# A change to a kernel

A Trainium2 kernel in Tile. Each change is traced through the code before it is run; then its result is given, and at the end why.

## The inputs

From the reference program:

~~~python
D_MODEL = 1024
BATCH = 1
SEQ = 1024
DEPTH = 1
DEC_BATCH = 8
DEC_SEQ = 1
PAST_LEN = 8192
PAGE_SIZE = 128
S5_WIDTH = D_MODEL // 2
S5_GROUP = 16
S5_GROUPS = S5_WIDTH // S5_GROUP
S5_STATE = 64
DT_MIN = 1e-3
DT_MAX = 1e-1
RWKV_HEAD = 64
RWKV_WIDTH = D_MODEL // 2
RWKV_HEADS = RWKV_WIDTH // RWKV_HEAD
W_LORA = 64
A_LORA = 64
G_LORA = 128
N_SHIFT = 3 * RWKV_WIDTH + W_LORA + A_LORA + G_LORA
RWKV_SPLITS = (RWKV_WIDTH, 2 * RWKV_WIDTH, 3 * RWKV_WIDTH, 3 * RWKV_WIDTH + W_LORA, 3 * RWKV_WIDTH + W_LORA + A_LORA)
N_IN = S5_WIDTH + N_SHIFT + 2 * D_MODEL
D_FF = 128 * ((8 * D_MODEL // 3 + 127) // 128)
N_MOD = 9
NORM_EPS = 1e-6
GN_EPS = 64e-5
kernel_name = 'hybrid_s5_rwkv7_macaron_adaln_step'
_first_inputs = setup_inputs
_narrow_inputs = setup_inputs
~~~

The reference program's inputs, by name, type and shape:

~~~text
x_prompt: float32 [1, 1024, 1024]
x_sample: float32 [8, 1, 1024]
c_prompt: float32 [1, 1024]
c_sample: float32 [8, 1024]
state_s5_re: float32 [8, 32, 64]
state_s5_im: float32 [8, 32, 64]
state_wkv: float32 [8, 8, 64, 64]
state_shift: float32 [8, 1792]
w_ada: float32 [1024, 9216]
b_ada: float32 [9216]
g_ffn1: float32 [1024]
g_mix: float32 [1024]
g_ffn2: float32 [1024]
g_final: float32 [1024]
ffn1_w1: float32 [1024, 2816]
ffn1_w3: float32 [1024, 2816]
ffn1_w2: float32 [2816, 1024]
ffn2_w1: float32 [1024, 2816]
ffn2_w3: float32 [1024, 2816]
ffn2_w2: float32 [2816, 1024]
w_in: float32 [1024, 4352]
mu_shift: float32 [1792]
s5_lam_re: float32 [32, 64]
s5_lam_im: float32 [32, 64]
s5_log_dt: float32 [32]
s5_b_re: float32 [32, 64, 16]
s5_b_im: float32 [32, 64, 16]
s5_c_re: float32 [32, 16, 64]
s5_c_im: float32 [32, 16, 64]
s5_d: float32 [512]
s5_glu_v: float32 [512, 1024]
s5_glu_g: float32 [512, 1024]
rwkv_w0: float32 [512]
rwkv_w2: float32 [64, 512]
rwkv_a0: float32 [512]
rwkv_a2: float32 [64, 512]
rwkv_g2: float32 [128, 512]
rwkv_k_k: float32 [512]
rwkv_k_a: float32 [512]
rwkv_r_k: float32 [8, 64]
rwkv_ln_w: float32 [512]
rwkv_ln_b: float32 [512]
rwkv_proj: float32 [512, 1024]
w_out: float32 [1024, 1024]
~~~

## The kernel

This version passes the check below. Parts that the changes do not touch are left out, as marked.

~~~python
import math
from contextlib import ExitStack
from itertools import cycle
import numpy as np
import concourse.bacc as bacc
import concourse.bass as bass
import concourse.tile as tile
from concourse import mybir
from concourse.bass_utils import run_bass_kernel_spmd
F32 = mybir.dt.float32
F32R = mybir.dt.float32r
I32 = mybir.dt.int32
U32 = mybir.dt.uint32
AF = mybir.ActivationFunctionType
ALU = mybir.AluOpType
AX = mybir.AxisListType
PSUM = bass.MemoryType.PSUM
DRAM = bass.MemoryType.DRAM
P = 128
D = 1024
KD = D // P
NP = 1024
NB = 8
T = NP + NB
CH = T // 3
LP = NP - 2 * CH
FF = 2816
NF = FF // P
NORM_EPS = 1e-6
GN_EPS = 64e-5
HS = (slice(0, 64), slice(64, 128))
CF = (("ident", P), ("ones", P), ("bones", P), ("su", 64), ("ui", 64), ("up", P), ("i64", 64))
CF_W = sum(w for _, w in CF)
def host_consts():
# ... lines 35 to 49 left out
    return np.ascontiguousarray(cf)
def cs(c):
    return slice(c * CH, (c + 1) * CH)
class Net:
    def __init__(self, tc, ins, outs, ctx):
        self.tc = tc
        self.nc = tc.nc
        self.i = ins
        self.o = outs
        self.io = {**ins, **outs}
        self.ctx = ctx
        self.n = 0
        self.gates = {}
        self.a = {}
    def nm(self, s):
        self.n += 1
        return f"{s}_{self.n}"
    def pool(self, ctx, name, bufs=1, space=None, side=None):
        kw = dict(name=name, bufs=bufs)
        if space is not None:
            kw["space"] = space
        if space is not DRAM:
            kw["reuse_waits"] = "tile"
        if side is not None:
            kw["side"] = side
        return ctx.enter_context(self.tc.tile_pool(**kw))
    def t(self, pool, shape, tag, dt=F32, bufs=None):
        kw = {} if bufs is None else {"bufs": bufs}
        return pool.tile(list(shape), dt, name=self.nm(tag), tag=tag, **kw)
# ... lines 79 to 97 left out
    def split(self, hi, lo, src):
        nc = self.nc
        nc.scalar.copy(hi, src)
        nc.vector.tensor_sub(lo, src, hi.bitcast(F32))
    def wload(self, *srcs, pool=None):
        nc = self.nc
        wp, (nr, nw) = pool or self.wp
# ... lines 105 to 115 left out
    def wcols(self, w, j, n=P):
        return self.wload(w[:, j * n:(j + 1) * n].rearrange("(k p) f -> p k f", p=P))
    def dense(self, terms, c, cols=None):
        nc = self.nc
        cols = cs(c) if cols is None else cols
        n = cols.stop - cols.start
        pt = self.t(self.pp, [P, n], next(self.banks))
        last = len(terms) - 1
        for q, (wh, wl, xh, xl) in enumerate(terms):
            nc.tensor.matmul(pt, wh, xh[:, cols], start=q == 0, stop=False)
            nc.tensor.matmul(pt, wh, xl[:, cols], start=False, stop=False)
            nc.tensor.matmul(pt, wl, xh[:, cols], start=False, stop=q == last)
        return pt
    def tr(self, out, in_):
        k = in_.shape[0]
        self.nc.tensor.transpose(out, in_, self.ident[:k, :k])
# ... lines 132 to 144 left out
        pt = self.t(self.pp, [P, KD, 9], "mm")
# ... lines 146 to 149 left out
        pt = self.t(self.pp, [P, 104], "mm")
# ... lines 151 to 161 left out
        pt = self.t(self.pp, [P, 512], "ada")
# ... lines 163 to 181 left out
    def norm_params(self, q, ks):
        nc = self.nc
        a = self.a[q]
        n = ks.stop - ks.start
        sc = self.mod[:, 24 * q + 8 + ks.start:24 * q + 8 + ks.stop, :]
        nc.vector.scalar_tensor_tensor(
            a[:, ks, :], sc, 1.0, self.gn[:, 8 * q + ks.start:8 * q + ks.stop].unsqueeze(2).to_broadcast([P, n, 9]),
            op0=ALU.add, op1=ALU.mult)
    def gate_params(self, q, mul):
        nc = self.nc
        if q not in self.gates:
            g = self.gates[q] = self.t(self.cp, [P, 8, 9], f"modG{q}")
            nc.vector.tensor_scalar(g, self.mod[:, 24 * q + 16:24 * q + 24, :], mul, None, op0=ALU.mult)
        return self.gates[q]
    def rsqrt(self, pt, scale, eps_col, pool, floor=None, n=CH, m=P, tmp=None):
        nc = self.nc
        sfx = "" if n == CH else str(n)
# ... lines 199 to 220 left out
        pt = self.t(self.pp, [P, CH], tag)
# ... lines 222 to 247 left out
    def norm_steps(self, h, q, pool, params=True):
        self.a[q] = self.t(self.cp, [P, 8, 9], f"modA{q}")
        if params:
            self.norm_params(q, slice(0, 8))
        rs = {}
        def scale(c, tag):
            rs[c] = self.rstd_chunk(h, c, pool, tag)
        return scale, lambda c, xh, xl: self.norm_apply(h, q, c, rs.pop(c), xh, xl, pool)
    def resid(self, h, hin, pt, g, d, c):
        nc = self.nc
        np_ = LP if c == 2 else CH
        c0 = c * CH
        nc.vector.scalar_tensor_tensor(
            h[d][:, c0:c0 + np_], pt[:, :np_], g[:, d, 0:1], hin[d][:, c0:c0 + np_],
            op0=ALU.mult, op1=ALU.add)
        if c == 2:
            tm = self.t(self.cp, [P, NB], "resid_s", bufs=4)
            nc.vector.tensor_mul(tm, pt[:, LP:], g[:, d, 1:9])
            nc.vector.tensor_add(h[d][:, NP:], tm, hin[d][:, NP:])
    def ffn(self, h, q, w1, w3, w2, xh, xl, gp, groups, hooks=None, wp2=None, wide=None):
        nc = self.nc
        def hidden(a1, a3, gh, gl, c):
            p1 = self.dense([(a1[0][:, k], a1[1][:, k], xh[k], xl[k]) for k in range(KD)], c)
            p3 = self.dense([(a3[0][:, k], a3[1][:, k], xh[k], xl[k]) for k in range(KD)], c)
            s = self.t(gp, [P, CH], "silu", bufs=2)
            nc.scalar.activation(s, p1, AF.Silu)
            nc.vector.tensor_mul(s, s, p3)
            self.split(gh[:, cs(c)], gl[:, cs(c)], s)
            if hooks is not None:
                next(hooks, None)
        def out(b, gt, c):
            g = self.gate_params(q, 0.5)
            for d in range(KD):
                ds_ = slice(d * P, (d + 1) * P)
                p2 = self.dense([(b[e][0][:, ds_], b[e][1][:, ds_], *gt[e]) for e in range(len(gt))], c)
                self.resid(h, h, p2, g, d, c)
        tiles = lambda: [self.t(gp, [P, T], tg, F32R, bufs=3) for tg in ("gh", "gl")]
        load2 = lambda fs: [self.wload(w2[f * P:(f + 1) * P, :], pool=wp2) for f in fs]
        for fs in groups:
            aw, gt, b = {}, {}, None
            for step in wide or ("H.0", "H.1", "O0", "O1", "O2"):
                if callable(step):
                    step()
                elif step[0] == "O":
                    b = b or load2(fs)
                    out(b, [gt[e] for e in range(len(fs))], int(step[1]))
                else:
                    cc, e = step[1:].split(".")
                    for e in (range(len(fs)) if e == "*" else (int(e),)):
                        if e not in aw:
                            aw[e] = self.wcols(w1, fs[e]), self.wcols(w3, fs[e])
                            gt[e] = tiles()
                        for c in (range(3) if cc == "" else (int(cc),)):
                            hidden(*aw[e], *gt[e], c)
# ... lines 302 to 393 left out
    def cmul(self, ore, oim, are, aim, bre, bim, t1, eng=None):
        e = eng or self.nc.vector
        e.tensor_mul(ore, are, bre)
        e.tensor_mul(t1, aim, bim)
        e.tensor_sub(ore, ore, t1)
        e.tensor_mul(oim, are, bim)
        e.tensor_mul(t1, aim, bre)
        e.tensor_add(oim, oim, t1)
# ... lines 402 to 417 left out
        pt = self.t(self.pp, [P, 3, 16], "ada")
# ... lines 419 to 530 left out
    def s5_quarter(self, qd, X, Xs, us, Z, h0, zs, dbc, pool, tag):
# ... lines 532 to 553 left out
        S = self.t(pool, [P, 4, 2, 144], "q_S")
        for gp in range(4):
# ... lines 556 to 561 left out
        R = self.t(pool, [P, 4, 2, P], "q_R")
# ... lines 563 to 571 left out
        for gp in range(4):
# ... lines 573 to 575 left out
        H = self.t(pool, [P, 4, 2, P + 1], "q_H")
# ... lines 577 to 621 left out
    def s5_mix(self, X, usT, zout, pool, tag="mm"):
        nc, v, i = self.nc, self.nc.vector, self.i
        self.s5_fin = self.t(pool, [P, 2, 16], "s5_fin", bufs=1)
        self.s5_xs = self.t(pool, [P, 2, NB, 16], "s5_xs", bufs=1)
        dbc = self.t(pool, [P, 512], "s5_dbc", bufs=1)
        nc.scalar.dma_start(dbc, i["s5_d"].rearrange("(o c) -> o c", o=1).to_broadcast([P, 512]))
        h0 = self.t(pool, [P, 2, NB, 16], "s5_h0", bufs=1)
        for z, nm in enumerate(("state_s5_re", "state_s5_im")):
            hr = self.t(pool, [P, P], "s5_hr", bufs=1)
            nc.scalar.dma_start(hr, i[nm].rearrange("b (gp g2) n -> (b gp) (g2 n)", g2=2))
            pt = self.t(self.pp, [P, P], tag)
            self.tr(pt, hr)
            v.tensor_copy(h0[:, z].rearrange("p b g -> p (b g)"), pt)
        Xs = self.t(pool, [16, 8, 8, 16], "s5_Xs", bufs=1)
        nc.gpsimd.memset(Xs, 0.0)
        us2 = self.t(pool, [P, 4, 16], "s5_us2", bufs=1)
        v.memset(us2, 0.0)
        pt = self.t(self.pp, [NB, 512], tag)
        for ct in range(4):
            self.tr(pt[:, ct * P:(ct + 1) * P], usT[:, ct, :])
        us = self.t(pool, [16, 2, 512], "s5_us", bufs=1)
        v.tensor_copy(us[0:NB, 0, :], pt)
        v.tensor_copy(us2[:, :, 8:16], usT)
        pt = self.t(self.pp, [16, 512], tag)
        for ct in range(4):
            self.tr(pt[:, ct * P:(ct + 1) * P], us2[:, ct, :])
        v.tensor_copy(us[:, 1, :], pt)
        zs = self.t(pool, [NB, 512], "s5_zs", bufs=1)
        Z = self.t(pool, [P, 8, 512], "s5_Z", bufs=1)
        for qd in range(4):
            self.s5_quarter(qd, X, Xs, us, Z, h0, zs, dbc, pool, tag)
        for ct in range(4):
            z = self.t(pool, [P, T], "s5_z", bufs=1)
            for hf in range(2):
                pt = self.t(self.pp, [P, 4, P], tag)
                for q in range(4):
                    self.tr(pt[:, q, :], Z[:, hf * 4 + q, ct * P:(ct + 1) * P])
                nc.scalar.copy(z[:, 0:NP].rearrange("p (q t) -> p t q", t=8)[:, hf * 4:hf * 4 + 4, :], pt)
            pt = self.t(self.pp, [P, NB], tag)
            self.tr(pt, zs[:, ct * P:(ct + 1) * P])
            v.tensor_copy(z[:, NP:], pt)
            zout(ct, z)
        for z, (a, b) in enumerate((("s5_re_prompt", "s5_re_sample"), ("s5_im_prompt", "s5_im_sample"))):
            pt = self.t(self.pp, [P, 2, P], tag)
            self.tr(pt[:16, 0, :], self.s5_fin[:, z, :])
            self.tr(pt[:, 1, :], self.s5_xs[:, z].rearrange("p b g -> p (b g)"))
            so = self.t(pool, [P, 2, P], "s5_so", bufs=1)
            v.tensor_copy(so[:16, 0, :], pt[:16, 0, :])
            v.tensor_copy(so[:, 1, :], pt[:, 1, :])
            nc.sync.dma_start(self.o[a].rearrange("o (gp g2) n -> (o gp) (g2 n)", g2=2), so[:16, 0, :])
            nc.sync.dma_start(self.o[b].rearrange("b (gp g2) n -> (b gp) (g2 n)", g2=2), so[:, 1, :])
    def rw_init(self, rows, keep, tag):
        nc, v, i = self.nc, self.nc.vector, self.i
        for q, nm in enumerate(("rwkv_w0", "rwkv_a0", "rwkv_k_k", "rwkv_k_a", "rwkv_ln_w", "rwkv_ln_b")):
            nc.sync.dma_start(rows[4 * q:4 * q + 4, :], i[nm].rearrange("(p c) -> p c", c=P))
        nc.sync.dma_start(rows[24:28, :], i["rwkv_r_k"].rearrange("(p h) c -> p (h c)", h=2))
        pt = self.t(self.pp, [P, 28], tag)
        self.tr(pt, rows)
        vec = self.t(keep, [P, 32], "rw_vec")
        v.tensor_copy(vec[:, 0:28], pt)
        v.tensor_scalar(vec[:, 28:32], vec[:, 12:16], -1.0, 1.0, op0=ALU.mult, op1=ALU.add)
        self.rv = {n: vec[:, 4 * q:4 * q + 4] for q, n in
                   enumerate(("w0", "a0", "kk", "ka", "lnw", "lnb", "rk", "ka1"))}
        wa2 = self.t(keep, [P, 2, 512], "rw_wa2")
        nc.gpsimd.memset(wa2, 0.0)
        nc.sync.dma_start(wa2[0:64, 0, :], i["rwkv_w2"])
        nc.sync.dma_start(wa2[64:128, 1, :], i["rwkv_a2"])
        g2 = self.t(keep, [P, 512], "rw_g2")
        nc.sync.dma_start(g2, i["rwkv_g2"])
        self.wa2, self.g2w = wa2, g2
    def rw_clear(self, pool):
        nc = self.nc
        zero = self.t(pool, [64, 4, 64], "kf", bufs=2)
        nc.gpsimd.memset(zero, 0.0)
        for tri in self.sInv:
            for x in tri[1:]:
                for h in range(2):
                    nc.sync.dma_start(self.inv_half(x, h), zero)
    def rw_lora(self, wad, gd):
        nc = self.nc
        nc.scalar.activation(wad[0:64, :], wad[0:64, :], AF.Tanh)
        nc.scalar.activation(gd, gd, AF.Sigmoid)
        self.wad, self.sgd = wad, gd
    @staticmethod
    def inv_half(x, h):
        return x.rearrange("(j h r) -> j h r", j=4, h=2)[:, h, 0:4096].rearrange("j (p c) -> p j c", c=64)
    @staticmethod
    def inv_diag(x):
        return x.rearrange("(q r) -> q r", r=1040)[:, 0:1024].rearrange("q (t s) -> q t s", s=64)[:, :, 0:16]
# ... lines 711 to 713 left out
        nc.scalar.activation(sw, sw, AF.Tanh, scale=0.5 * math.exp(-0.5))
# ... lines 715 to 726 left out
    def rw_part(n):
        pp, qd = divmod(n, 8)
        return slice(128 * qd, 128 * qd + 128), [(2 * pp + a, slice(128 * a, 128 * a + 128)) for a in range(2)]
    def rw_prep(self, n, pool):
# ... lines 731 to 733 left out
        new = lambda tag, bufs=1: self.t(pool, [P, 256], tag, bufs=bufs)
# ... lines 735 to 737 left out
        pt = self.t(self.pp, [P, 2, 256], "sv")
# ... lines 739 to 749 left out
        c3 = lambda x: x.rearrange("p (c t) -> p c t", t=64)
        def scan(dst):
            def f(e, r):
                v.memset(dst[:, :, 0:1], 1.0)
                v.tensor_mul(dst[:, :, 1:65], c3(e), c3(r))
                for c in range(4):
                    v.tensor_tensor_scan(dst[:, c, 1:65], dst[:, c, 1:65], zero, 1.0, op0=ALU.mult, op1=ALU.add)
            return f
# ... lines 758 to 771 left out
    def rw_solve(self, n, q, pool):
        nc, v, gp = self.nc, self.nc.vector, self.nc.gpsimd
        qd = n % 8
        tok, pairs = self.rw_part(n)
        opp = HS[::-1]
# ... lines 777 to 780 left out
        R = self.t(pool, [P, 4, 2, 64], "R", bufs=2)
        W = self.t(pool, [P, 4, 2, 2, 64], "W", bufs=3)
# ... lines 783 to 806 left out
        for h, (hs, op, pm) in enumerate(zip(HS, opp, pms)):
            nc.scalar.copy(At[hs], pm[hs, :, 0])
            v.tensor_mul(W[op, :, 0, h], pm[op, :, 0], mk(self.k["su"][op], 64))
            v.tensor_mul(W[:, :, 1, h], pm[:, :, 1], mk(self.k["ui"], P))
        Au = []
        sA, sX, sY = self.sInv[n % 2]
        for h, hs in enumerate(HS):
            nc.sync.dma_start(self.inv_half(sA, h), At[hs])
        qa = self.t(pool, [32, 16, 16], "qa")
# ... lines 816 to 828 left out
        X, Y = (self.t(pool, [P, 4, 64], tag, bufs=2) for tag in ("Xs", "Ys"))
        for z, (dr, t) in enumerate(((sX, X), (sY, Y))):
            nc.sync.dma_start(self.inv_diag(dr), qx[:, z])
            for h, hs in enumerate(HS):
                nc.sync.dma_start(t[hs], self.inv_half(dr, h))
        for z in range(2):
            au = self.t(pool, [P, 4, 64], f"Au{z}")
            gp.tensor_mul(au, At, mk(self.k["up"][:, 64 * z:64 * z + 64], P))
            Au.append(au)
        return dict(W=W, rs=rs, bk=bk, Au=Au, X=X, Y=Y, r=r, dT=dT)
    def rw_quad(self, n, q, sv, pool):
        nc, v = self.nc, self.nc.vector
        tok, pairs = self.rw_part(n)
        opp = HS[::-1]
        vv = self.t(pool, [P, 256], "vq", bufs=2)
        for p, ts in pairs:
            nc.sync.dma_start(vv[:, ts], self.mix_src(p, 2, tok))
        vx = self.t(pool, [P, 5, 64], "vx", bufs=2)
        nc.gpsimd.memset(vx[HS[0], 0], 0.0)
        nc.gpsimd.memset(vx[HS[1], 4], 0.0)
        vxf = vx.rearrange("p c t -> p (c t)")
        for p, ts in pairs:
            nc.sync.dma_start(vxf[HS[0], 64 + ts.start:64 + ts.stop], self.mix_src(p, 2, tok)[HS[0]])
            nc.sync.dma_start(vxf[HS[1], ts], self.mix_src(p, 2, tok)[HS[1]])
        pk = self.t(self.pp, [P, 4, P], "qd")
        for j in range(4):
            self.tr(pk[:, j], sv["bk"][:, j])
        WS = self.t(pool, [P, 4, P], "WS", bufs=2)
        nc.scalar.copy(WS, pk)
        pv = self.t(self.pp, [P, 4, P], "qd")
        for j in range(4):
            self.tr(pv[:, j], vxf[:, 64 * j:64 * j + P])
        SUV = self.t(pool, [P, 4, 2, 2, 64], "SUV", bufs=2)
        for h, (hs, op) in enumerate(zip(HS, opp)):
            nc.scalar.copy(SUV[op, :, h], pv[op, :, hs].unsqueeze(2).to_broadcast([64, 4, 2, 64]))
        rk = self.t(pool, [P, 256], "rk")
        for p, ts in pairs:
            v.scalar_tensor_tensor(rk[:, ts], sv["r"][:, ts], self.rv["rk"][:, p:p + 1], q["kp"][:, ts],
                                   op0=ALU.mult, op1=ALU.mult)
        pb = self.t(self.pp, [P, 256], "qd")
        nc.tensor.matmul(pb, self.k["bones"], rk, start=True, stop=True)
        bon = self.t(pool, [P, 256], "bon", bufs=2)
        v.tensor_mul(bon, pb, vv)
        X, Y = sv["X"], sv["Y"]
        i64 = self.k["i64"].unsqueeze(1).to_broadcast([P, 4, 64])
        def prod(l, r, to=HS):
            pt = self.t(self.pp, [P, 4, 64], "qd")
            for j in range(4):
                for hs, t in zip(HS, to):
                    nc.tensor.matmul(pt[t, j], l[hs, j], r[hs, j], start=True, stop=True)
            return pt
        for z in range(2):
            Pm = self.t(pool, [P, 4, 64], "Pm")
            v.tensor_add(Pm, prod(sv["Au"][z], X), i64)
            if z == 0:
                X2 = self.t(pool, [P, 4, 64], "X2")
                nc.scalar.copy(X2, prod(Y, Pm))
                X = X2
            Y2 = self.t(pool, [P, 4, 64], f"Y{z}", bufs=1 + z)
            nc.scalar.copy(Y2, prod(Pm, Y, opp if z else HS))
            Y = Y2
        return dict(W=sv["W"], WS=WS, rs=sv["rs"], Y=Y, SUV=SUV, dT=sv["dT"], bon=bon)
    def rw_chain(self, m, nxt, pool):
        nc, v = self.nc, self.nc.vector
        py = self.t(self.pp, [P, 2, 4, 64], "y")
        pc = self.t(self.pp, [P, 4, 2, 64], "ch")
        mm = nc.tensor.matmul
        SUV, W, WS, Y, rs = (m[x] for x in ("SUV", "W", "WS", "Y", "rs"))
        hh = list(zip(range(2), HS, HS[::-1]))
        for c in range(2):
            px, pu, ps = (pc[:, (3 * c + k) % 4] for k in range(3))
            js = ((0, c), (1, 2 + c))
            both = lambda x: x.rearrange("p (a c) t -> p c a t", a=2)[:, c]
            for a, j in js:
                for h, hs, op in hh:
                    mm(px[op, a], W[:, j, 0, h], SUV[:, j, h, 0], start=True, stop=True)
            x0 = self.t(pool, [P, 2, 64], "x0", bufs=2)
            nc.scalar.copy(x0, px)
            for a, j in js:
                for h, hs, op in hh:
                    mm(pu[hs, a], Y[op, j], x0[op, a], start=True, stop=True)
            v.tensor_copy(both(SUV[HS[0], :, 0, 1]), pu[HS[0]])
            nc.scalar.copy(both(SUV[HS[1], :, 1, 1]), pu[HS[1]])
            for a, j in js:
                for h, hs, op in hh:
                    mm(ps[hs, a], WS[:, j, hs], SUV[:, j, h, 1], start=True, stop=True)
            for a, j in js:
                for h, hs, op in hh:
                    dst = SUV[hs, j + 1, h, 0] if c == 0 else nxt(a, h, hs)
                    v.scalar_tensor_tensor(dst, SUV[hs, j, h, 0], m["dT"][hs, a, c:c + 1], ps[hs, a],
                                           op0=ALU.mult, op1=ALU.add)
            for a, j in js:
                for h, hs, op in hh:
                    mm(py[hs, 0, j], W[:, j, 1, h], SUV[:, j, h, 1], start=True, stop=False)
                for h, hs, op in hh:
                    mm(py[hs, 0, j], rs[hs, j], SUV[hs, j, h, 0], start=False, stop=True)
        return py
    def rw_tail(self, n, py, bon, pool):
# ... lines 927 to 938 left out
        v.tensor_mul(y, y, bc(self.rsqrt(s2, 1.0 / 64, 1, pool, n=4)))
        pt, pg = (py[:, z].rearrange("p j t -> p (j t)") for z in (1, 0))
        for j in range(4):
            for hs in HS:
                nc.tensor.matmul(py[hs, 1, j], y[hs, j], self.ident[hs, hs], start=True, stop=True)
        o = self.t(pool, [P, 256], "t_o", bufs=2)
        for p, ts in pairs:
            v.tensor_scalar(o[:, ts], pt[:, ts], self.rv["lnw"][:, p:p + 1], self.rv["lnb"][:, p:p + 1],
                            op0=ALU.mult, op1=ALU.add)
        v.tensor_add(o, o, bon)
        for p, ts in pairs:
            nc.tensor.matmul(pg[:, ts], self.g2w[:, p * P:(p + 1) * P], self.sgd[:, tok], start=True, stop=True)
        v.tensor_mul(o, o, pg)
        for p, ts in pairs:
            nc.sync.dma_start(self.sO[p][:, tok], o[:, ts])
    def rw_run(self, pool):
        nc, v = self.nc, self.nc.vector
        q, sv, mq = {}, {}, {}
        def quad(n):
            mq[n] = self.rw_quad(n, q.pop(n), sv.pop(n), pool)
            if n % 8 == 0:
                for h, hs in enumerate(HS):
                    for a in range(2):
                        v.memset(mq[n]["SUV"][hs, 2 * a, h, 0], 0.0)
        for s in range(-5, 16):
            if s + 1 == 0:
                quad(0)
            if s >= 0:
                if s < 15:
                    quad(s + 1)
                if s % 8 < 7:
                    nxt = lambda a, h, hs: mq[s + 1]["SUV"][hs, 2 * a, h, 0]
                else:
                    so = self.t(pool, [P, 2, 64], "So", bufs=2)
                    nxt = lambda a, h, hs: so[hs, a]
                py = self.rw_chain(mq[s], nxt, pool)
                last = mq[s]["dT"][:, :, 2:3]
                self.rw_tail(s, py, mq.pop(s)["bon"], pool)
                if s % 8 == 7:
                    v.tensor_mul(so, so, last.to_broadcast([P, 2, 64]))
                    pt = self.t(self.pp, [P, 2, 64], "ch")
                    for hs in HS:
                        for a in range(2):
                            nc.tensor.matmul(pt[hs, a], so[hs, a], self.ident[hs, hs], start=True, stop=True)
                    so = self.t(pool, [P, 2, 64], "So", bufs=2)
                    v.tensor_copy(so, pt)
                    for a, (p, _) in enumerate(self.rw_part(s)[1]):
                        nc.sync.dma_start(self.o["wkv_prompt"][0, 2 * p:2 * p + 2].rearrange("h i j -> (h i) j"), so[:, a])
            if 0 <= s + 3 < 16:
                sv[s + 3] = self.rw_solve(s + 3, q[s + 3], pool)
            if s + 5 < 16:
                q[s + 5] = self.rw_prep(s + 5, pool)
    def rw_sample_vectors(self, pool, tag="sv"):
        nc, v = self.nc, self.nc.vector
        smp = slice(NP, T)
# ... lines 994 to 999 left out
        for w, dst in enumerate((r, kf, vv)):
# ... lines 1001 to 1003 left out
        pt = ps([P, 2, 4, NB])
# ... lines 1005 to 1032 left out
    def rw_sample(self, pool, keep, tag="mm"):
# ... lines 1034 to 1041 left out
        S = []
# ... lines 1043 to 1054 left out
        for ib in range(2):
# ... lines 1056 to 1067 left out
            v.tensor_add(si, si, x)
            for ih, hs in enumerate(HS):
                c0 = 2048 * ih + 1024 * ib
                nc.sync.dma_start(st("wkv_sample")[:, c0:c0 + 1024], si[hs].rearrange("p i j -> p (i j)"))
            v.tensor_mul(x, si, row(4))
            v.reduce_sum(yr[:, i16], x, axis=AX.X)
        sy = self.sS.rearrange("r c -> (r c)")[0:4096].rearrange("(r c) -> r c", c=64)
        for ih, hs in enumerate(HS):
            nc.sync.dma_start(sy[:, 32 * ih:32 * ih + 32], yr[hs])
        yo = self.t(pool, [32, P], "smo", bufs=1)
        nc.sync.dma_start(yo, sy.rearrange("(r h) c -> r (h c)", h=2))
        pt = ps([P, 32])
# ... lines 1080 to 1083 left out
        pt = ps([P, NB, 4])
        nc.tensor.matmul(fl(pt), self.k["bones"], fl(tmp), start=True, stop=True)
        v.tensor_mul(bon, pt, vv)
        pt = ps([P, NB, 4])
        nc.tensor.matmul(fl(pt), self.k["bones"], fl(y), start=True, stop=True)
        v.scalar_tensor_tensor(y, pt, -1.0 / 64, y, op0=ALU.mult, op1=ALU.add)
        v.tensor_mul(tmp, y, y)
        pt = ps([P, 32])
# ... lines 1092 to 1096 left out
        pt = ps([P, 4, NB])
# ... lines 1098 to 1103 left out
    def mix_init(self, pool, sp):
        nc, v, i = self.nc, self.nc.vector, self.i
        mu = self.t(pool, [P, 14], "mu")
        shT = self.t(pool, [P, 14, NB], "shT")
        last = self.t(pool, [P, 14, 9], "last")
        self.mu, self.shT, self.last = mu, shT, last
        self.edge = self.t(pool, [P, 14], "edge")
        rows = self.t(sp, [14, P], "mu_rows")
        nc.scalar.dma_start(rows, i["mu_shift"].rearrange("(j c) -> j c", c=P))
        sh = self.t(sp, [NB * 14, P], "sh_rows")
        nc.scalar.dma_start(sh, i["state_shift"].rearrange("b (j c) -> (b j) c", c=P))
        pt = self.t(self.pp, [P, (NB + 1) * 14], "ada")
        self.tr(pt[:, 0:14 * NB], sh)
        self.tr(pt[:, 14 * NB:], rows)
        v.tensor_copy(mu, pt[:, 14 * NB:])
        v.tensor_copy(shT, pt[:, 0:14 * NB].rearrange("p (b j) -> p j b", j=14))
    def rwkv_tiles(self, js, xh, xl, pool, dst=None, after=None):
        nc, v = self.nc, self.nc.vector
        ws = [self.wcols(self.i["w_in"], 4 + j) for j in js]
        for c in range(3):
            for j, w in zip(js, ws):
                pt = self.dense([(w[0][:, k], w[1][:, k], xh[k], xl[k]) for k in range(KD)], c)
                cur = self.t(pool, [P, CH + 1], "gate")
                if c == 0:
                    v.memset(cur[:, 0:1], 0.0)
                else:
                    v.tensor_copy(cur[:, 0:1], self.edge[:, j:j + 1])
                nc.scalar.copy(cur[:, 1:], pt)
                if c < 2:
                    v.tensor_copy(self.edge[:, j:j + 1], cur[:, CH:])
                to = (dst or {}).get(j)
                d = self.t(pool, [P, CH + 1], "gate")[:, 0:CH] if to is None else to[:, cs(c)]
                n = LP if c == 2 else CH
                v.tensor_sub(d[:, 0:n], cur[:, 0:n], cur[:, 1:n + 1])
                if c == 2:
                    v.tensor_sub(d[:, LP:], self.shT[:, j, :], cur[:, LP + 1:])
                    v.tensor_copy(self.last[:, j, :], cur[:, LP:])
                v.scalar_tensor_tensor(d, d, self.mu[:, j:j + 1], cur[:, 1:], op0=ALU.mult, op1=ALU.add)
                if to is None:
                    nc.sync.dma_start(self.sMix[j][:, cs(c)], d)
            if after is not None:
                after(c)
    def shift_out(self, pool):
        nc = self.nc
        for j in range(0, 14, 2):
            so = self.t(pool, [P, CH + 1], "gate")[0:9, 0:256]
            pt = self.t(self.pp, [9, 2, P], "mm")
            for q in range(2):
                self.tr(pt[:, q, :], self.last[:, j + q, :])
            nc.scalar.copy(so.rearrange("b (j c) -> b j c", c=P), pt)
            nc.sync.dma_start(self.o["shift_prompt"][:, j * P:(j + 2) * P], so[0:1])
            nc.sync.dma_start(self.o["shift_sample"][:, j * P:(j + 2) * P], so[1:9])
    def s5_in(self, xh, xl, X, usT, pool):
        nc, v = self.nc, self.nc.vector
        ws = []
        for q in range(4):
            src = self.i["w_in"][q * 256:(q + 1) * 256, 0:512].rearrange("(k p) f -> p k f", p=P)
            hi, lo = self.wload(src)
            ws += [(hi[:, 0], lo[:, 0]), (hi[:, 1], lo[:, 1])]
        def proj(cols):
            pt = self.t(self.pp, [P, 512], "mm")
            for k in range(KD):
                a, b = xh[k][:, cols], xl[k][:, cols]
                nc.tensor.matmul(pt, a, ws[k][0], start=k == 0, stop=False)
                nc.tensor.matmul(pt, a, ws[k][1], start=False, stop=False)
                nc.tensor.matmul(pt, b, ws[k][0], start=False, stop=k == KD - 1)
            return pt
        for s in range(8):
            pt = proj(slice(s, NP, 8))
            nc.scalar.copy(X[:, :, s, :], pt.rearrange("p (g c) -> p g c", c=16))
        pt = proj(slice(T - P, T))
        us = self.t(pool, [P, 512], "s5_us", bufs=1)
        v.tensor_copy(us, pt)
        pq = self.t(self.pp, [P, 4, P], "mm")
        for ct in range(4):
            self.tr(pq[:, ct, :], us[:, ct * P:(ct + 1) * P])
        v.tensor_copy(usT, pq[:, :, P - NB:])
    def gate_tiles(self, js, xh, xl, pool, after=None):
        nc = self.nc
        ws = [self.wcols(self.i["w_in"], 18 + j) for j in js]
        for c in range(3):
            for j, w in zip(js, ws):
                pt = self.dense([(w[0][:, k], w[1][:, k], xh[k], xl[k]) for k in range(KD)], c)
                g = self.t(pool, [P, CH + 1], "gate")[:, 0:CH]
                nc.scalar.activation(g, pt, AF.Sigmoid)
                nc.sync.dma_start(self.sGate[j][:, cs(c)], g)
            if after is not None:
                after(c)
    def glu_tile(self, d, z, pool, pool2=None):
        nc, v = self.nc, self.nc.vector
        col = lambda nm: self.i[nm][:, d * P:(d + 1) * P].rearrange("(k p) f -> p k f", p=P)
        hi, lo = self.wload(col("s5_glu_v"), col("s5_glu_g"))
        for c in range(3):
            pg = self.dense([(hi[:, 4 + k], lo[:, 4 + k], *z[k]) for k in range(4)], c)
            sg = self.t(pool, [P, CH + 1], "gate")[:, 0:CH]
            with self.tc.high_priority(offset=30000):
                nc.scalar.activation(sg, pg, AF.Sigmoid)
            pv = self.dense([(hi[:, k], lo[:, k], *z[k]) for k in range(4)], c)
            ga = self.t(pool2 or pool, [P, CH + 1], "gate")[:, 0:CH]
            nc.sync.dma_start(ga, self.sGate[d][:, cs(c)])
            with self.tc.high_priority(offset=30000):
                v.tensor_mul(sg, sg, pv)
            (nc.gpsimd if pool2 else v).tensor_mul(sg, sg, ga)
            (nc.gpsimd if pool2 else nc.sync).dma_start(self.sMs[d][:, cs(c)], sg)
    def merge(self, h, o, mtile, pools, wp2, before, after):
        nc, v = self.nc, self.nc.vector
        g = self.gate_params(1, 1.0)
        for grp in range(4):
            ms = []
            ds2 = (2 * grp, 2 * grp + 1)
            for d in ds2:
                hi, lo = self.wload(self.i["rwkv_proj"][:, d * P:(d + 1) * P].rearrange("(k p) f -> p k f", p=P))
                mh, ml = mtile(d), mtile(d)
                for c in range(3):
                    gb, m5 = (self.t(pool, [P, CH + 1], "gate")[:, 0:CH] for pool in pools)
                    nc.sync.dma_start(gb, self.sGate[8 + d][:, cs(c)])
                    nc.sync.dma_start(m5, self.sMs[d][:, cs(c)])
                    pt = self.dense([(hi[:, k], lo[:, k], *o[k]) for k in range(4)], c)
                    v.tensor_mul(gb, gb, pt)
                    v.tensor_add(gb, gb, m5)
                    self.split(mh[:, cs(c)], ml[:, cs(c)], gb)
                ms.append((mh, ml))
                if grp == 0 and d == 0:
                    before()
            b = [self.wload(self.i["w_out"][d * P:(d + 1) * P, :], pool=wp2) for d in ds2]
            for c in range(3):
                for d in range(KD):
                    ds_ = slice(d * P, (d + 1) * P)
                    p2 = self.dense([(b[e][0][:, ds_], b[e][1][:, ds_], *ms[e]) for e in range(2)], c)
                    self.resid(h, h, p2, g, d, c)
                if grp == 3:
                    after(c)
class PsumTags:
    def __init__(self, net, ctx, name, bufs):
        self.pool = net.pool(ctx, name, 1, PSUM)
        self.bufs = bufs
    def tile(self, shape, dt, name=None, tag=None):
        return self.pool.tile(shape, dt, name=name, tag=tag, bufs=self.bufs[tag])
def hybrid_step(tc, ins, outs):
    with ExitStack() as ctx:
        N = Net(tc, ins, outs, ctx)
        nc = tc.nc
        N.consts()
        N.dp = N.pool(ctx, "scratch", 1, DRAM)
        N.sMix = [N.t(N.dp, [P, T], f"sMix{j}") for j in range(12)]
        N.sGate = [N.t(N.dp, [P, T], f"sGate{j}") for j in range(16)]
        N.sMs = [N.t(N.dp, [P, T], f"sMs{j}") for j in range(8)]
        N.sInv = [[N.t(N.dp, [32 * 1040], f"sInv{j}{z}") for z in range(3)] for j in range(2)]
        N.sS = N.t(N.dp, [64, 384], "sS")
# ... lines 1253 to 1256 left out
        def xtiles(side):
            return [N.t(xp, [P, T], f"x{side}", F32R, bufs=8) for _ in range(8)]
        s1, bg, nm = ExitStack(), ExitStack(), ExitStack()
        N.wp = N.pool(s1, "w1"), (2, 3)
        N.banks = cycle(["mm"])
        N.pp = PsumTags(N, s1, "pp1", {"mm": 6, "ada": 2})
        hp = N.pool(s1, "h1")
        h = [N.t(hp, [P, T], f"h{k}") for k in range(KD)]
        ml = N.pool(ctx, "mixv", side="right")
        adap = N.pool(bg, "ada", 6, side="right")
        xh, xl = xtiles("a"), xtiles("b")
        lp, np_ = N.pool(nm, "ld", 1, side="right"), N.pool(nm, "nm1", side="right")
        gp = N.pool(s1, "g1")
        w123 = lambda n: [ins[f"ffn{n}_w{j}"] for j in (1, 3, 2)]
        groups = [(f, f + 1) for f in range(0, NF, 2)]
        N.ada_init(lp)
        N.load_x(h, 0, lp)
        scale, apply = N.norm_steps(h, 0, np_, params=False)
        for hf in range(2):
            for _ in N.ada_steps([hf * 512, 1024 + hf * 512], adap):
                pass
            N.norm_params(0, slice(4 * hf, 4 * hf + 4))
            if hf == 0:
                scale(0, "mm")
                N.load_x(h, 1, lp)
        def chunk(c):
            def f():
                if c == 2:
                    N.load_x(h, 2, lp)
                scale(c, "mm")
                apply(c, xh, xl)
            return f
        def background():
            for _ in range(3):
                yield
            for q, _ in enumerate(N.ada_steps([2048, 2560], adap)):
                if q % 3 == 2:
                    yield
            for r in range(3):
                yield from N.ada_steps([3072 + 2048 * r + 512 * q for q in range(4)], adap)
            N.mix_init(ml, s5p)
            yield from N.s5_prep(s5p)
        hooks = background()
        apply(0, xh, xl)
        N.ffn(h, 0, *w123(1), xh, xl, gp, groups[:1], hooks, wide=(
            "H0.0", chunk(1), "H1.0", chunk(2), "H2.0", "H.1", "O0", "O1", "O2"))
        nm.close()
        s5p = N.pool(bg, "s5p", side="right")
        N.ffn(h, 0, *w123(1), xh, xl, gp, groups[1:-1], hooks)
        for _ in hooks:
            pass
        bg.close()
        s2 = ExitStack()
        mp = N.pool(s2, "mix", 4, side="right")
        w2 = N.pool(s2, "w2", side="right"), (1, 2)
        scale, apply = N.norm_steps(h, 1, N.pool(s1, "nm2"))
        N.ffn(h, 0, *w123(1), xh, xl, gp, groups[-1:], wide=(
            "H.*", "O0", "O1", lambda: scale(0, "ada"), "O2", lambda: apply(0, xh, xl), lambda: scale(1, "ada")))
        N.mix_src = lambda p, w, tok: N.sMix[w * 4 + p][:, tok]
        N.wp = w2
        def late(c):
            if c == 0:
                apply(1, xh, xl)
                scale(2, "ada")
            elif c == 1:
                apply(2, xh, xl)
                for k in range(KD):
                    nc.sync.dma_start(sH[k], h[k])
        N.rwkv_tiles((4, 0), xh, xl, mp, after=late)
        s1.close()
        wl = N.pool(s2, "lora", side="right")
        wad = N.t(wl, [P, T], "wad")
        gd = N.t(wl, [P, T], "gd")
        with ExitStack() as st:
            N.pp = PsumTags(N, st, "pp2", {"mm": 4, "s5": 4})
            with ExitStack() as s5:
                sp = N.pool(s5, "s5")
                X = N.t(sp, [P, 32, 8, 16], "s5_X")
                usT = N.t(sp, [P, 4, NB], "s5_usT")
                with ExitStack() as s5w:
                    N.wp = N.pool(s5w, "w5"), (2, 5)
                    N.rwkv_tiles((12, 13), xh, xl, mp, {12: wad, 13: gd})
                    N.rw_lora(wad, gd)
                    N.rw_init(N.t(mp, [P, CH + 1], "gate")[0:28, 0:P], wl, "mm")
                    N.s5_in(xh, xl, X, usT, N.pool(s5w, "s5i"))
                    N.wp = w2
                N.s5_mix(X, usT, lambda ct, z: nc.sync.dma_start(sZ[ct], z), N.pool(s5, "s5m"), "s5")
            for q in (8, 5, 1, 9, 6, 2, 10):
                N.rwkv_tiles((q,), xh, xl, mp)
        sp = ExitStack()
        N.pp = PsumTags(N, sp, "pp3", {"mm": 2, "sv": 2, "qd": 2, "ch": 1, "y": 1})
        with ExitStack() as st:
            rp = N.pool(st, "rw")
            N.rw_clear(rp)
            mark = tc.tile_snap_priority()
            for q in (7, 3, 11):
                N.rwkv_tiles((q,), xh, xl, mp)
            with tc.high_priority(offset=tc.tile_snap_priority() - mark + 10000):
                N.rw_run(rp)
        for j in range(14):
            N.gate_tiles((j,), xh, xl, mp)
            if j == 1:
                N.shift_out(mp)
        def reload(tiles, src, c):
            for k in range(4):
                raw = N.t(mp, [P, CH + 1], "gate")[:, 0:CH]
                nc.sync.dma_start(raw, src[k][:, cs(c)])
                N.split(tiles[2 * k][:, cs(c)], tiles[2 * k + 1][:, cs(c)], raw)
        def reload_z(c):
            with tc.high_priority(offset=30000):
                reload(xh, sZ, c)
        N.banks = cycle(["mm", "sv", "mm", "qd"])
        N.gate_tiles((14, 15), xh, xl, mp, reload_z)
        z, o = (list(zip(x[0::2], x[1::2])) for x in (xh, xl))
        for d in range(2):
            N.glu_tile(d, z, mp)
        sp.close()
        N.banks = cycle(["mm"])
        N.pp = PsumTags(N, ctx, "pp4", {"mm": 7, "sm": 1})
        mg = N.pool(s2, "mg", 4, side="right")
        for c in range(2):
            reload(xl, sO, c)
        with ExitStack() as st:
            N.rw_sample_vectors(wl, "sm")
            N.rw_sample(N.pool(st, "sm", side="right"), wl, "sm")
        for d in range(2, KD):
            N.glu_tile(d, z, mp, mg)
        reload(xl, sO, 2)
        w3 = N.pool(ctx, "w3"), (1, 2)
        hp = N.pool(ctx, "h3")
        h = [N.t(hp, [P, T], f"h3{k}") for k in range(KD)]
        load_h = lambda: [nc.sync.dma_start(h[k], sH[k]) for k in range(KD)]
        with ExitStack() as nm:
            scale, apply = N.norm_steps(h, 2, N.pool(nm, "nm3"))
            with ExitStack() as st:
                m3 = N.pool(st, "m3", 4)
                mt = lambda d: N.t(xp, [P, T], "xa", F32R, bufs=8) if d < 6 else N.t(m3, [P, T], "m3", F32R)
                N.merge(h, o, mt, (mp, mg), w3, load_h, lambda c: scale(0, "sm") if c == 1 else None)
            s2.close()
            xh, xl = xtiles("b"), xtiles("a")
            apply(0, xh, xl)
            scale(1, "sm")
            N.wp = N.pool(ctx, "wF2", side="right"), (2, 4)
            N.ffn(h, 2, *w123(2), xh, xl, N.pool(nm, "g20"), groups[:1], wp2=w3, wide=(
                "H0.*", lambda: apply(1, xh, xl), lambda: scale(2, "sm"), "H1.*", lambda: apply(2, xh, xl), "H2.*",
                "O0", "O1", "O2"))
        gp = N.pool(ctx, "g2")
        N.ffn(h, 2, *w123(2), xh, xl, gp, groups[1:-1], wp2=w3)
        fp = N.pool(ctx, "fin")
        gf = N.t(fp, [P, D], "gf")
        nc.sync.dma_start(gf, ins["g_final"].rearrange("(o c) -> o c", o=1).to_broadcast([P, D]))
        fin = lambda c: lambda: N.final_out(h, c, fp, gf)
        N.ffn(h, 2, *w123(2), xh, xl, gp, groups[-1:], wp2=w3, wide=(
            "H0.*", "H1.*", "O0", "H2.0", fin(0), "H2.1", "O1", fin(1), "O2", fin(2)))
_OUTS = (
    ("y_prompt", (1, NP, D)), ("y_sample", (NB, 1, D)),
    ("s5_re_prompt", (1, 32, 64)), ("s5_im_prompt", (1, 32, 64)),
    ("wkv_prompt", (1, 8, 64, 64)), ("shift_prompt", (1, 1792)),
    ("s5_re_sample", (NB, 32, 64)), ("s5_im_sample", (NB, 32, 64)),
    ("wkv_sample", (NB, 8, 64, 64)), ("shift_sample", (NB, 1792)),
)
def kernel(**inputs):
    arrays = {n: np.ascontiguousarray(a) for n, a in inputs.items()}
    arrays["k_cf"] = host_consts()
    nc = bacc.Bacc("TRN2", target_bir_lowering=False, num_devices=1)
    ins = {n: nc.dram_tensor(n, a.shape, mybir.dt.from_np(a.dtype), kind="ExternalInput").ap()
           for n, a in arrays.items()}
    outs = {n: nc.dram_tensor(n, s, F32, kind="ExternalOutput").ap() for n, s in _OUTS}
    with tile.TileContext(nc) as tc:
        hybrid_step(tc, ins, outs)
    res = run_bass_kernel_spmd(nc, [arrays], core_ids=[0])
    r = res.results[0]
    return tuple(np.asarray(r[n]) for n, _ in _OUTS)
~~~

## The check

Each version is built for the chip and then run in the instruction-level simulator with its race detector on. The run must end, and the outputs must be finite and agree with the reference within bounds. A version can fail by a data race, a semaphore race, a deadlock, NaN or inf, wrong values, a read of memory that it has not written, or a refusal by the build. The simulator fills memory that was never written with NaN and refuses most reads of bytes that still belong to an earlier tile. Tile gives a tile its slot at its first write; tiles of one tag take their slots in the order in which the code first writes them, while other ready work may be reordered; a deadlock over slots is found when the kernel is built. The race detector takes semaphore waits and drains, with what follows from them, as order. Queue order serves between TensorE's matmuls and transposes, except in the row-tile case below; on another engine it does not order a compute instruction's write after an earlier compute instruction's read, whatever the distance. It also counts as data races, when nothing orders them, two engines on one PSUM bank and 32-partition quadrant, reads included; two matmuls from different row tiles of one tiling mode into one bank and quadrant; and two Pool instructions in which different Q7 cores both read or both write the same 16 partitions, the cores being counted from each operand's start partition. A wait on an engine's compute instruction covers its earlier compute instructions. Most reads of SBUF or PSUM bytes last written under another tensor's name are refused, padding included.

## Change 1, to the kernel above

~~~diff
--- before.py
+++ after.py
@@ -1117,36 +1117,37 @@
         self.tr(pt[:, 14 * NB:], rows)
         v.tensor_copy(mu, pt[:, 14 * NB:])
         v.tensor_copy(shT, pt[:, 0:14 * NB].rearrange("p (b j) -> p j b", j=14))
-    def rwkv_tiles(self, js, xh, xl, pool, dst=None, after=None):
+    def rwkv_tiles(self, js, xh, xl, pool, dst=None, after=None, offset=0):
         nc, v = self.nc, self.nc.vector
         ws = [self.wcols(self.i["w_in"], 4 + j) for j in js]
         for c in range(3):
             for j, w in zip(js, ws):
                 pt = self.dense([(w[0][:, k], w[1][:, k], xh[k], xl[k]) for k in range(KD)], c)
-                cur = self.t(pool, [P, CH + 1], "gate")
-                if c == 0:
-                    v.memset(cur[:, 0:1], 0.0)
-                else:
-                    v.tensor_copy(cur[:, 0:1], self.edge[:, j:j + 1])
-                nc.scalar.copy(cur[:, 1:], pt)
-                if c < 2:
-                    v.tensor_copy(self.edge[:, j:j + 1], cur[:, CH:])
-                to = (dst or {}).get(j)
-                d = self.t(pool, [P, CH + 1], "gate")[:, 0:CH] if to is None else to[:, cs(c)]
-                n = LP if c == 2 else CH
-                v.tensor_sub(d[:, 0:n], cur[:, 0:n], cur[:, 1:n + 1])
-                if c == 2:
-                    v.tensor_sub(d[:, LP:], self.shT[:, j, :], cur[:, LP + 1:])
-                    v.tensor_copy(self.last[:, j, :], cur[:, LP:])
-                v.scalar_tensor_tensor(d, d, self.mu[:, j:j + 1], cur[:, 1:], op0=ALU.mult, op1=ALU.add)
-                if to is None:
-                    nc.sync.dma_start(self.sMix[j][:, cs(c)], d)
+                with self.tc.high_priority(offset=offset):
+                    cur = self.t(pool, [P, CH + 1], "gate")
+                    if c == 0:
+                        v.memset(cur[:, 0:1], 0.0)
+                    else:
+                        v.tensor_copy(cur[:, 0:1], self.edge[:, j:j + 1])
+                    nc.scalar.copy(cur[:, 1:], pt)
+                    if c < 2:
+                        v.tensor_copy(self.edge[:, j:j + 1], cur[:, CH:])
+                    to = (dst or {}).get(j)
+                    d = self.t(pool, [P, CH + 1], "gate")[:, 0:CH] if to is None else to[:, cs(c)]
+                    n = LP if c == 2 else CH
+                    v.tensor_sub(d[:, 0:n], cur[:, 0:n], cur[:, 1:n + 1])
+                    if c == 2:
+                        v.tensor_sub(d[:, LP:], self.shT[:, j, :], cur[:, LP + 1:])
+                        v.tensor_copy(self.last[:, j, :], cur[:, LP:])
+                    v.scalar_tensor_tensor(d, d, self.mu[:, j:j + 1], cur[:, 1:], op0=ALU.mult, op1=ALU.add)
+                    if to is None:
+                        nc.sync.dma_start(self.sMix[j][:, cs(c)], d)
             if after is not None:
                 after(c)
     def shift_out(self, pool):
         nc = self.nc
         for j in range(0, 14, 2):
-            so = self.t(pool, [P, CH + 1], "gate")[0:9, 0:256]
+            so = self.t(pool, [P, CH], "silu", bufs=2)[0:9, 0:256]
             pt = self.t(self.pp, [9, 2, P], "mm")
             for q in range(2):
                 self.tr(pt[:, q, :], self.last[:, j + q, :])
@@ -1196,13 +1197,11 @@
         for c in range(3):
             pg = self.dense([(hi[:, 4 + k], lo[:, 4 + k], *z[k]) for k in range(4)], c)
             sg = self.t(pool, [P, CH + 1], "gate")[:, 0:CH]
-            with self.tc.high_priority(offset=30000):
-                nc.scalar.activation(sg, pg, AF.Sigmoid)
+            nc.scalar.activation(sg, pg, AF.Sigmoid)
             pv = self.dense([(hi[:, k], lo[:, k], *z[k]) for k in range(4)], c)
             ga = self.t(pool2 or pool, [P, CH + 1], "gate")[:, 0:CH]
             nc.sync.dma_start(ga, self.sGate[d][:, cs(c)])
-            with self.tc.high_priority(offset=30000):
-                v.tensor_mul(sg, sg, pv)
+            v.tensor_mul(sg, sg, pv)
             (nc.gpsimd if pool2 else v).tensor_mul(sg, sg, ga)
             (nc.gpsimd if pool2 else nc.sync).dma_start(self.sMs[d][:, cs(c)], sg)
     def merge(self, h, o, mtile, pools, wp2, before, after):
@@ -1311,7 +1310,7 @@
         w2 = N.pool(s2, "w2", side="right"), (1, 2)
         scale, apply = N.norm_steps(h, 1, N.pool(s1, "nm2"))
         N.ffn(h, 0, *w123(1), xh, xl, gp, groups[-1:], wide=(
-            "H.*", "O0", "O1", lambda: scale(0, "ada"), "O2", lambda: apply(0, xh, xl), lambda: scale(1, "ada")))
+            "H0.*", "O0", "H1.*", lambda: scale(0, "ada"), "O1", "H2.*", lambda: apply(0, xh, xl), "O2", lambda: scale(1, "ada")))
         N.mix_src = lambda p, w, tok: N.sMix[w * 4 + p][:, tok]
         N.wp = w2
         def late(c):
@@ -1342,7 +1341,7 @@
                     N.wp = w2
                 N.s5_mix(X, usT, lambda ct, z: nc.sync.dma_start(sZ[ct], z), N.pool(s5, "s5m"), "s5")
             for q in (8, 5, 1, 9, 6, 2, 10):
-                N.rwkv_tiles((q,), xh, xl, mp)
+                N.rwkv_tiles((q,), xh, xl, mp, offset=30000)
         sp = ExitStack()
         N.pp = PsumTags(N, sp, "pp3", {"mm": 2, "sv": 2, "qd": 2, "ch": 1, "y": 1})
         with ExitStack() as st:
@@ -1350,13 +1349,11 @@
             N.rw_clear(rp)
             mark = tc.tile_snap_priority()
             for q in (7, 3, 11):
-                N.rwkv_tiles((q,), xh, xl, mp)
+                N.rwkv_tiles((q,), xh, xl, mp, offset=30000)
             with tc.high_priority(offset=tc.tile_snap_priority() - mark + 10000):
                 N.rw_run(rp)
         for j in range(14):
             N.gate_tiles((j,), xh, xl, mp)
-            if j == 1:
-                N.shift_out(mp)
         def reload(tiles, src, c):
             for k in range(4):
                 raw = N.t(mp, [P, CH + 1], "gate")[:, 0:CH]
@@ -1402,6 +1399,7 @@
                 "O0", "O1", "O2"))
         gp = N.pool(ctx, "g2")
         N.ffn(h, 2, *w123(2), xh, xl, gp, groups[1:-1], wp2=w3)
+        N.shift_out(gp)
         fp = N.pool(ctx, "fin")
         gf = N.t(fp, [P, D], "gf")
         nc.sync.dma_start(gf, ins["g_final"].rearrange("(o c) -> o c", o=1).to_broadcast([P, D]))
~~~

### Trace

1. The diff, in order.
 - `rwkv_tiles`: new argument `offset=0`; the body after `dense` moves under `high_priority(offset=offset)`. Touches "gate" tiles (`mp`, 4 slots), `edge`, `last`, `sMix`.
 - `shift_out`: `so` becomes a "silu" tile `[P, CH]`, `bufs=2`, sliced `[0:9, 0:256]`.
 - `glu_tile`: two `high_priority(offset=30000)` blocks go; the sigmoid and the multiply remain.
 - First FFN, last group: `"H.*", "O0", "O1", ...` becomes `"H0.*", "O0", "H1.*", scale(0), "O1", "H2.*", apply(0), "O2", scale(1)`. Touches the weight slots of `N.wp`, `gh`/`gl`, "silu", PSUM "mm" and "ada".
 - Calls for (8, 5, 1, 9, 6, 2, 10) and (7, 3, 11) pass `offset=30000`.
 - `N.shift_out(mp)` after gate tile 1 goes; `N.shift_out(gp)` appears after the middle groups of the second FFN.

2. `rwkv_tiles`. Does the priority block change any data order? The instructions and operands are the same. For c=0, `cur[:, 0:1]` is memset and `edge[:, j]` takes `cur[:, CH:]`; for c=1 the column is copied from `edge` and then rewritten; for c=2 it is only copied. Those are tracked reads and writes of one tile, so a priority does not remove the dependency. Each iteration first writes `cur` and then, where `to` is None, `d`, in "gate", which fits 4 slots. The matmuls feeding `pt` keep normal priority, and the raised copy simply waits for them. Closed by the unchanged dataflow.

3. `shift_out`. Who owns the bytes? CH = 1032 // 3 = 344, so `0:256` fits, and `c=P` splits 256 into j=2 by 128. The copy writes partitions 0 to 8 and columns 0 to 255; the DMAs read `so[0:1]` and `so[1:9]`, exactly that area, under the same tile's name. The pool argument is `gp`, the pool "g2", where `hidden` already makes `[P, CH]` "silu" tiles with `bufs=2`, so no space is added. Seven trips (j = 0, 2, ..., 12) pass through two slots, each released by its two DMAs.

4. `shift_out`'s sources at the new place. `N.pp` is "pp4" with `"mm": 7`, so the tag exists; `[9, 2, P]` fp32 is 1024 bytes per partition, inside one 2 KiB bank. `last` lives in `ml`, opened on `ctx`, so it is still allocated. The c == 2 trips write columns 4, 0, 12, 13, 8, 5, 1, 9, 6, 2, 10, 7, 3, 11, which are all 14. The transpose takes `[P, 9]` to `[9, P]`, and ScalarE may read PSUM. Closed.

5. `glu_tile`. Does losing the priority lose an order? `sg` is written by the sigmoid, multiplied by `pv`, then by `ga`. These are true dependencies through the tile. First writes in "gate" remain `sg`, then `ga`; with `pool2` they are in separate pools. Only timing moves. Closed.

6. The `wide` tuple, data side. `scale(0)` reads chunk 0 of `h` after `"O0"` wrote it through `resid`. `apply(0, xh, xl)` overwrites chunk 0 of `xh`/`xl`, last read by `"H0.*"`, which is earlier in the code; `"H2.*"` reads chunk 2. `scale(1)` follows `"O1"`. `late(0)` applies chunk 1 after `"H1.*"`. Values are right on this side.

7. The `wide` tuple, slots of `gh`/`gl`. `tiles()` makes one of each per e, with `bufs=3`; two e need two slots. Closed.

8. The `wide` tuple, weight slots. `N.wp = N.pool(s1, "w1"), (2, 3)`, and `wload` unpacks `(nr, nw)`, so nr=2, nw=3. Its body is partly left out. Does nw count live split weights? The printed uses bear on it: `"w2"` (1, 2) carries the two weights of `rwkv_tiles((4, 0), ...)`; `"w3"` (1, 2) carries the two of `load2`; `"wF2"` (2, 4) carries the four of the second FFN's `"H0.*", "H1.*"`, with w2 sent to `wp2=w3`. Each count matches the number of weights held at once. So "w1" holds three.

9. Old schedule by hand. `"H.*"` gives cc = "" and e over (0, 1). For e=0, weights A=w1(e0) and B=w3(e0) take slots 1 and 2, and all three chunks run, after which A and B have no reader left. For e=1, C takes slot 3 and E=w3(e1) takes slot 1 when A is released. Then `load2` writes F and G into slots freed by B and C. Every wait is on an earlier reader.

10. New schedule, first step. `"H0.*"` splits into cc = "0", e = "*". For e=0: A and B load; `hidden(e0, 0)` writes p1, p3. For e=1: C=w1(e1) takes slot 3, and E=w3(e1) is the fourth weight. Its first write needs a released slot. The oldest is A, still read by `hidden(e0, 1)` in `"H1.*"` and `hidden(e0, 2)` in `"H2.*"`, since `if e not in aw` keeps it for those calls. B and C are likewise read in `"H2.*"`.

11. Could the scheduler run `hidden(e0, 1)` and `hidden(e0, 2)` early, freeing A? Their PSUM tiles carry tag "mm" (`N.banks = cycle(["mm"])`, 6 slots), and tiles of one tag are first written in code order. In that order stand p1 and p3 of `hidden(e0, 0)`, p1 of `hidden(e1, 0)`, then p3 of `hidden(e1, 0)`, which multiplies by E. The p1 of `hidden(e0, 1)` comes behind it, and behind the eight `"O0"` tiles as well. So p3 of (e1, 0) waits for E, E waits for A's last reader, and that reader's PSUM tile stands behind p3. The cycle is closed on every schedule.

12. Would one extra slot open it? `"O0"` then calls `load2(fs)` with `wp2` None, hence on the same `self.wp`: F and G are the fifth and sixth weights, while A, B, C and E are still wanted by `"H1.*"` and `"H2.*"`. Six live weights stand against three slots. The first group's tuple avoids this by interleaving only e=0 (`"H0.0"`, `"H1.0"`, `"H2.0"`, then `"H.1"`), holding two weights.

13. Remaining calls with `offset=30000`. The pass for (7, 3, 11) writes `sMix` rows that `rw_quad` and `rw_prep` read; DRAM tiles are tracked, so raising the writers cannot let a reader pass them. Nothing else is found.

14. Weighing. The moved `shift_out` and the priorities close. The new tuple asks for a fourth weight while all three slots have later readers held behind it by PSUM tag order; no race or wrong value can be reached before that. The only unseen part is the body of `wload`, and the printed slot counts all agree on nw. The forecast is a slot deadlock found when the kernel is built.

Verdict before the run: it deadlocks (chance of passing: 5 in 100).

### Result

The version deadlocked.

~~~text
DeadlockException: Deadlock detected!
Tile wh_1310_8556 (needed by I-8559, InstTensorCopy from kernel.py::100) is waiting for a slot of tag 'wh' of pool 'w1' (bufs=3); all of that tag's slots are held by wh_1296_8481, wh_1299_8487, wh_1307_8550.
Tile wr_1320_8624 (needed by I-8627, InstDMACopy from kernel.py::113) is waiting for a slot of tag 'wr' of pool 'w1' (bufs=2); all of that tag's slots are held by wr_1309_8555, wr_1317_8618.
Tile wr_1632_10951 (needed by I-10954, InstDMACopy from kernel.py::113) is waiting for a slot of tag 'wr' of pool 'w2' (bufs=1); all of that tag's slots are held by wr_1620_10845.
Tile wh_1621_10846 (needed by I-10849, InstTensorCopy from kernel.py::100) is waiting for a slot of tag 'wh' of pool 'w2' (bufs=2); all of that tag's slots are held by wh_1400_9169, wh_1403_9175.
If the tiles on a line above must be live at the same time, raise bufs= for their tag or give some of them another tag.
  line 1423, in kernel: with tile.TileContext(nc) as tc:
~~~

## Trying a fix

Steps 10 to 12 found it: `wh_1310_8556` is E, and `wh_1296_8481`, `wh_1299_8487`, `wh_1307_8550` are A, B, C in the three slots of `w1`. The repair must finish e=0 first and place the two `load2` weights in the already open `w2`.

~~~diff
--- before.py
+++ after.py
@@ -1310,6 +1310,6 @@
         w2 = N.pool(s2, "w2", side="right"), (1, 2)
         scale, apply = N.norm_steps(h, 1, N.pool(s1, "nm2"))
-        N.ffn(h, 0, *w123(1), xh, xl, gp, groups[-1:], wide=(
-            "H0.*", "O0", "H1.*", lambda: scale(0, "ada"), "O1", "H2.*", lambda: apply(0, xh, xl), "O2", lambda: scale(1, "ada")))
+        N.ffn(h, 0, *w123(1), xh, xl, gp, groups[-1:], wp2=w2, wide=(
+            "H.0", "H0.1", "O0", "H1.1", lambda: scale(0, "ada"), "O1", "H2.1", lambda: apply(0, xh, xl), "O2", lambda: scale(1, "ada")))
         N.mix_src = lambda p, w, tok: N.sMix[w * 4 + p][:, tok]
         N.wp = w2
~~~

After `"H.0"`, A and B have no later reader, so E can enter `w1`. C and E then stay live in three slots, while F and G fill the two of `w2`; the weights of `rwkv_tiles((4, 0), ...)` follow after `"O2"`. No pool grows. The remaining risk is a left-out detail of `wload` in `w2`, or a fault in the raised epilogues or the moved `shift_out`, which the deadlock hid. Neither shows in the printed code. Chance of passing: 86 in 100.

The patched version passed the check.

The run confirms that the new order and the `w2` slots together let the build finish, not that both are needed; it was not run on a chip. "must finish e=0 first and place" is too strong: the kernel at the top keeps its `load2` weights in `w1` under `"H.*"`. The patch cures the fault. It gives up the interleaving of the first e's chunks 1 and 2 with `"O0"` and `"O1"`.

## Why change 1 failed

The check's text gives the rule: tiles of one tag are first written in code order. A slot can therefore pass on only if its holder's last reader does not stand behind the tile that waits for it. Before the change `"H.*"` ran all three chunks of the first e before the fourth weight, the second e's `w3`, was needed, so every wait was on an earlier reader.

On a chip. The build stops while the instructions are being ordered, so no program exists and nothing reaches a chip.

The trace in hindsight. The forecast was right. Steps 10 and 11 decided it.

Step 14 is loose: "the printed slot counts all agree on nw". `"w5"` is `(2, 5)`, while `s5_in` holds four weights and `rwkv_tiles((12, 13), ...)` two, so that count does not equal the weights held by either call. The same step calls the body of `wload` the only unseen part, but `rstd_chunk` and `norm_apply`, which `scale` and `apply` call, are left out as well.

Step 8 read the values (2, 3) from the code but inferred what nw counts from such uses, since `wload` is partly left out; the message's slot counts for 'wh' and 'wr' settle it. Step 13 names reads by `rw_prep`, which is partly left out, so that part is not shown.

Step 12's six live weights against three slots recounts correctly. In the last group of the first FFN, the patched version never has more than two weights per pool with readers still behind a later load: the second e's pair in "w1" and the `load2` pair in "w2". Its pass also bears out the trace's finding that the priorities and the moved `shift_out` hold under the check.

To carry over. When a loop is reordered to interleave chunks across weight sets, count the weights whose last reader is now held behind the first use of the next weight, by data or by the tag order of the PSUM outputs. If they fill the pool's slots, the next load can never be placed.
